# A change to a kernel

A Trainium2 kernel in Tile. Each change is traced through the code before it is run; then its result is given, and at the end why.

## The inputs

From the reference program:

~~~python
D_MODEL = 2048
BATCH = 1
SEQ = 256
DEPTH = 2
GRID_W = 64
CTX_LEN = 256
EPS = 1e-6
NA_HEADS = 8
NA_HEAD_DIM = 128
WIN_R = 8
WIN_C = 16
MLA_HEADS = 8
MLA_Q_RANK = 512
MLA_KV_RANK = 512
MLA_NOPE_DIM = 128
MLA_ROPE_DIM = 64
MLA_V_DIM = 128
MLA_SCALE = (MLA_NOPE_DIM + MLA_ROPE_DIM) ** -0.5
Q_BLOCK = 128
ROPE_BASE = 10000.0
DN_QK_HEADS = 16
DN_V_HEADS = 32
DN_K_DIM = 128
DN_V_DIM = 128
CONV_K = 5
CHUNK = 64
NA_WIDTH = NA_HEADS * NA_HEAD_DIM
MLA_WIDTH = MLA_HEADS * MLA_V_DIM
AB_MIX_WIDTH = NA_WIDTH + MLA_WIDTH
AB_SPLITS = (NA_WIDTH, NA_WIDTH, NA_WIDTH, MLA_Q_RANK, MLA_KV_RANK, MLA_ROPE_DIM, AB_MIX_WIDTH)
AB_IN_WIDTH = sum(AB_SPLITS)
DN_QK_WIDTH = DN_QK_HEADS * DN_K_DIM
DN_MIX_WIDTH = DN_V_HEADS * DN_V_DIM
DN_CONV_WIDTH = 2 * DN_QK_WIDTH + DN_MIX_WIDTH
DN_SPLITS = (DN_CONV_WIDTH, DN_MIX_WIDTH, 2 * DN_V_HEADS, 2 * DN_V_HEADS)
DN_IN_WIDTH = sum(DN_SPLITS)
F32 = jnp.float32
kernel_name = 'hybrid_na_mla_gdn_prefix_trunk'
def setup_inputs(seed: int = 0) -> dict:
    key = jax.random.key(seed)
    ks = iter(jax.random.split(key, 32))
    nrm = lambda shape, scale: jax.random.normal(next(ks), shape, F32) * scale
    ne, no = (DEPTH + 1) // 2, DEPTH // 2
    d = D_MODEL
    dt = jnp.exp(jax.random.uniform(next(ks), (no, 2, DN_V_HEADS), F32, minval=float(np.log(1e-3)), maxval=float(np.log(1e-1))))
    return {
        'x': nrm((BATCH, SEQ, d), 1.0),
        'c': nrm((BATCH, d), 1.0),
        'ctx': nrm((BATCH, CTX_LEN, d), 1.0),
        'c_ctx': nrm((d,), 1.0),
        'ab_w_mod': nrm((ne, d, 3 * d), d ** -0.5),
        'ab_b_mod': nrm((ne, 3 * d), 0.02),
        'ab_norm': 1.0 + nrm((ne, d), 0.1),
        'ab_w_in': nrm((ne, d, AB_IN_WIDTH), d ** -0.5),
        'ab_rpb': nrm((ne, NA_HEADS, 2 * WIN_R - 1, 2 * WIN_C - 1), 0.5),
        'ab_q_norm': 1.0 + nrm((ne, MLA_Q_RANK), 0.1),
        'ab_w_qb': nrm((ne, MLA_Q_RANK, MLA_HEADS * (MLA_NOPE_DIM + MLA_ROPE_DIM)), MLA_Q_RANK ** -0.5),
        'ab_kv_norm': 1.0 + nrm((ne, MLA_KV_RANK), 0.1),
        'ab_w_kvb': nrm((ne, MLA_KV_RANK, MLA_HEADS * (MLA_NOPE_DIM + MLA_V_DIM)), MLA_KV_RANK ** -0.5),
        'ab_w_out': nrm((ne, AB_MIX_WIDTH, d), AB_MIX_WIDTH ** -0.5),
        'dn_w_mod': nrm((no, d, 3 * d), d ** -0.5),
        'dn_b_mod': nrm((no, 3 * d), 0.02),
        'dn_norm': 1.0 + nrm((no, d), 0.1),
        'dn_w_in': nrm((no, d, DN_IN_WIDTH), d ** -0.5),
        'dn_conv': nrm((no, CONV_K, DN_CONV_WIDTH), CONV_K ** -0.5),
        'dn_a_log': jnp.log(jax.random.uniform(next(ks), (no, 2, DN_V_HEADS), F32, minval=1.0, maxval=16.0)),
        'dn_dt_bias': dt + jnp.log(-jnp.expm1(-dt)),
        'dn_o_norm': 1.0 + nrm((no, DN_V_DIM), 0.1),
        'dn_w_out': nrm((no, DN_MIX_WIDTH, d), DN_MIX_WIDTH ** -0.5),
        'final_norm': 1.0 + nrm((d,), 0.1),
    }
def setup_inputs(seed=0):
    import zlib
    import numpy as np
    out = dict(_drawn_inputs(seed))
    spreads = {}
    factors = {'ab_b_mod': 3.918,
     'ab_q_norm': 8.0,
     'ab_kv_norm': 4.017,
     'ab_rpb': 3.858,
     'dn_b_mod': 4.105}
    for name, (base, spread) in spreads.items():
        noise = np.random.default_rng([zlib.crc32(name.encode()), seed]).standard_normal(out[name].shape)
        drawn = base * np.exp(spread * noise) if base else spread * noise
        out[name] = __import__('jax').numpy.asarray(drawn.astype(out[name].dtype))
    for name, factor in factors.items():
        out[name] = (out[name] * factor).astype(out[name].dtype)
    return out
~~~

## The kernel

This version passes the check below. Parts that the changes do not touch are left out, as marked.

~~~python
import math
from contextlib import ExitStack, nullcontext
import concourse.bass as bass
import concourse.tile as tile
from concourse import mybir
from concourse._compat import with_exitstack
F32 = mybir.dt.float32
F32R = mybir.dt.float32r
AF = mybir.ActivationFunctionType
ALU = mybir.AluOpType
AX = mybir.AxisListType
PSUM = bass.MemoryType.PSUM
D = 2048
KT = 16
S = 256
T = 512
EPS = 1e-6
NA_SCALE = 128 ** -0.5
MLA_SCALE = 192 ** -0.5
NEG = -1.0e30
@with_exitstack
def trunk_kernel(ctx: ExitStack, tc: tile.TileContext, g):
    nc = tc.nc
    V, A, PE, P = nc.vector, nc.scalar, nc.tensor, nc.gpsimd
    const = ctx.enter_context(tc.tile_pool(name="const", bufs=1))
    wp = ctx.enter_context(tc.tile_pool(name="wp", bufs=2))
    big = ctx.enter_context(tc.tile_pool(name="big", bufs=1))
    dram = ctx.enter_context(tc.tile_pool(name="dram", bufs=1, space=bass.MemoryType.DRAM))
    mmp = ctx.enter_context(tc.tile_pool(name="mmp", bufs=2, space=PSUM))
    def mm_tile():
        return mmp.tile([128, T], F32, name="mm", tag="mm")
    def scratch(name, shape):
        return dram.tile(shape, F32, name=name, tag=name)
    def cst(name, shape, src=None):
        t = const.tile(shape, F32, name=name, tag=name)
        if src is not None:
            nc.scalar.dma_start(t, src)
        return t
    cc = cst("cc", [128, KT, 2], g["cond"])
    ident = cst("ident", [128, 128], g["ident"])
    ones = cst("ones", [128, 128])
    V.memset(ones, 1.0)
    half = cst("half", [128, 4])
    V.memset(half, -0.5)
    root = cst("root", [128, 4])
    V.memset(root, 0.5)
    epsv = cst("epsv", [128, 4])
    V.memset(epsv, EPS)
    vecs = cst("vecs", [128, 16 * 3 + 8 + 48 * 2 + 1], g["vecs"])
    ab_gain, dn_gain, f_gain = vecs[:, 0:16], vecs[:, 16:32], vecs[:, 32:48]
    q_gain, kv_gain = vecs[:, 48:52], vecs[:, 52:56]
    ab_bmod, dn_bmod = vecs[:, 56:104], vecs[:, 104:152]
    o_gain = vecs[:, 152:153]
    mods = [cst(f"mod{l}", [128, 48, 2]) for l in range(2)]
    Am = [cst(f"Am{l}", [128, KT, 2]) for l in range(2)]
    def load_raw(src, n=1024):
        raw = wp.tile([128, 1024], F32, name="raw", tag="raw", bufs=4)
        nc.sync.dma_start(raw[:, :n], src)
        return raw
    def split(raw, m=1024):
        hi = wp.tile([128, 1024], F32R, name="whi", tag="whi", bufs=3)
        lo = wp.tile([128, 1024], F32R, name="wlo", tag="wlo", bufs=3)
        A.copy(hi[:, :m], raw[:, :m])
        V.tensor_tensor(lo[:, :m], raw[:, :m], hi[:, :m].bitcast(F32), op=ALU.subtract)
        return hi, lo
    def load_split(src, n=2048):
        return [split(load_raw(src[:, c:min(n, c + 1024)], min(1024, n - c)), min(1024, n - c))
                for c in range(0, n, 1024)]
    def dense(ps, w, off, kt, xh, xl, k0=0, sl=slice(0, T), first=True, last=True):
        for k in range(kt):
            c = off + k * 128
            wh, wl = w[c // 1024]
            c = slice(c % 1024, c % 1024 + 128)
            PE.matmul(ps, wh[:, c], xh[:, k0 + k, sl], start=first and k == 0, stop=False)
            PE.matmul(ps, wh[:, c], xl[:, k0 + k, sl], start=False, stop=False)
            end = PE.matmul(ps, wl[:, c], xh[:, k0 + k, sl], start=False, stop=last and k == kt - 1)
        return end.ins
    def dense2(ps, w, off, kt, x, k0=0, first=True, last=True):
        p2 = ps.rearrange("p (c s) -> p c s", c=2)
        for k in range(kt):
            c = off + k * 128
            wh, wl = w[c // 1024]
            c = slice(c % 1024, c % 1024 + 128)
            start, stop = first and k == 0, last and k == kt - 1
            if stop:
                PE.matmul(p2[:, 0], wl[:, c], x[:, 0, k0 + k], start=False, stop=False)
            PE.matmul(p2, wh[:, c], x[:, :, k0 + k], start=start, stop=stop)
            if not stop:
                PE.matmul(p2[:, 0], wl[:, c], x[:, 0, k0 + k], start=False, stop=False)
    def sliced(wsrc, units, k0, n, xh, xl, pst, first, last):
        m = 128 * n
        raw = wp.tile([128, 1024], F32, name="raw", tag="raw", bufs=4)
        for e in range(2):
            nc.sync.dma_start(raw[:, m * e:m * e + m], wsrc[units[e]][:, 128 * k0:128 * k0 + m])
        w = split(raw, 2 * m)
        for e in range(2):
            dense(pst[e], [w], m * e, n, xh, xl, k0=k0, first=first, last=last)
    mod_loads = []
    def adaln(l, ps, pm, tp, order, bufs=3, after=None):
        wm, bmod, gain = ((g["ab_wm"], ab_bmod, ab_gain), (g["dn_wm"], dn_bmod, dn_gain))[l]
        for f0, n in order:
            ch, m = f0 // 4, 128 * n
            pmod = ps.tile([128, 512], F32, name="pmod", tag=pm[0], bufs=1)
            for kg in range(4):
# ... lines 105 to 107 left out
                if half == 0:
                    raw = [tp.tile([128, 1024], F32, name="mraw", tag="mraw", bufs=bufs) for _ in range(4 * m // w)]
# ... lines 110 to 121 left out
            acc = tp.tile([128, 512], F32, name="macc", tag="mraw", bufs=bufs)
            V.tensor_copy(acc[:, :m], pmod[:, :m])
            pt = ps.tile([128, 4, 128], F32, name="pmt", tag=pm[1], bufs=1)
# ... lines 125 to 135 left out
    def adaln_lanes(l, ps, pm, tp, chunks, after=None):
        wm, bmod, gain = ((g["ab_wm"], ab_bmod, ab_gain), (g["dn_wm"], dn_bmod, dn_gain))[l]
        for ch in chunks:
            acc = tp.tile([128, 2, 512], F32, name="lacc", tag="lacc", bufs=1)
            for kg in range(4):
                for i in range(2):
                    raw = tp.tile([128, 2, 512], F32, name="mraw", tag="mraw", bufs=3)
                    with tc.issue_after(after) if after else nullcontext():
                        nc.sync.dma_start(raw, wm[ch, kg].rearrange("p (q c) -> p q c", q=4)[:, 2 * i:2 * i + 2])
                    for q in range(2):
                        k = 4 * kg + 2 * i + q
                        for s in range(2):
                            if k == 0:
                                V.tensor_scalar(acc[:, s], raw[:, q], cond[:, k, s:s + 1], None, op0=ALU.mult)
                            else:
                                V.scalar_tensor_tensor(acc[:, s], raw[:, q], cond[:, k, s:s + 1], acc[:, s],
                                                       op0=ALU.mult, op1=ALU.add)
                    if i == 0 or kg < 3:
                        yield
            pt = ps.tile([128, 4, 2], F32, name="pml", tag=pm, bufs=1)
            for j in range(4):
                for s in range(2):
                    PE.matmul(pt[:, j, s:s + 1], acc[:, s, j * 128:j * 128 + 128], ones[:, 0:1], start=True, stop=True)
            f = slice(4 * ch, 4 * ch + 4)
            md = mods[l][:, f]
            V.tensor_tensor(md, pt, bmod[:, f].unsqueeze(2).broadcast_to([128, 4, 2]), op=ALU.add)
            if 4 <= ch < 8:
                f = slice(4 * ch - 16, 4 * ch - 12)
                V.tensor_scalar(Am[l][:, f], md, 1.0, None, op0=ALU.add)
                V.tensor_tensor(Am[l][:, f], Am[l][:, f], gain[:, f].unsqueeze(2).broadcast_to([128, 4, 2]), op=ALU.mult)
            yield
    def steps(it, n=1000):
        for _ in range(n):
            if next(it, it) is it:
                break
    def rstd_bcast(squares, nb, dim, ps, tag, tp, sq_tag="sq"):
        ss = ps.tile([128, 4], F32, name="ss", tag=tag, bufs=1)
        for tb in range(nb):
            for i, t in enumerate(squares[tb]):
                PE.matmul(ss[:, tb:tb + 1], t, ones[:, 0:1], start=i == 0, stop=i == len(squares[tb]) - 1)
        ms = tp.tile([128, 4], F32, name="ms", tag="ms")
        V.tensor_scalar(ms[:, :nb], ss[:, :nb], 1.0 / dim, EPS, op0=ALU.mult, op1=ALU.add)
        rs = tp.tile([128, 4], F32, name="rs", tag="rs")
        P.tensor_tensor(rs[:, :nb], ms[:, :nb], half[:, :nb], op=ALU.pow)
        dg = tp.tile([128, 4, 128], F32, name="dg", tag=sq_tag)
        rb = ps.tile([128, 512], F32, name="rb", tag=tag, bufs=1)
        for tb in range(nb):
            V.tensor_scalar(dg[:, tb], ident, rs[:, tb:tb + 1], None, op0=ALU.mult)
            PE.matmul(rb[:, tb * 128:(tb + 1) * 128], ones, dg[:, tb], start=True, stop=True)
        return rb
    def blocks_of(*tiles, n=T):
        return [[t[:, c:c + 128] for t in tiles] for c in range(0, n, 128)]
    def add_squares(acc, srcs, first, tp, n=T, sq_tag="sq", last=False):
        sq = acc if first else tp.tile([128, T], F32, name="sq", tag=sq_tag)
        m = n // len(srcs)
        for i, x in enumerate(srcs):
            A.activation(sq[:, i * m:(i + 1) * m], x, AF.Square)
        if not first and not last:
            V.tensor_tensor(acc[:, :n], acc[:, :n], sq[:, :n], op=ALU.add)
        return sq
    def modulate(l, src, rb, hh, hl, tp, ks=range(KT)):
        for k in ks:
            h = tp.tile([128, T], F32, name="mh", tag="mh", bufs=3)
# ... lines 199 to 210 left out
    def parts_tile(name):
        return big.tile([128, 2, KT, T], F32R, name=name, tag="hx")
    hx = parts_tile("hx")
    hh, hl = hx[:, 0], hx[:, 1]
    x1d = scratch("x1d", [128, KT, S])
    wab = g["ab_w"]
    abx = tc.alloc_tile_pool(name="abx", bufs=1)
    cond = abx.tile([128, KT, 32], F32, name="cond", tag="cond")
    xA = abx.tile([128, KT, S], F32, name="xA", tag="xA")
    xB = abx.tile([128, KT, S], F32, name="xB", tag="xB")
    NS, NP, MB = 16, 4, 7
    TR = 2
    with tc.tile_pool(name="s0", bufs=2) as tp, tc.tile_pool(name="s0p", bufs=1, space=PSUM) as ps:
        V.memset(cond, 0.0)
        A.activation(cond[:, :, 0:2], cc, AF.Silu)
        xs = ((xA, g["xT"]), (xB, g["cT"]))
        for j in range(0, KT, 4):
            for x, src in xs:
                nc.sync.dma_start(x[:, j:j + 4], src[:, j:j + 4])
        xq = tp.tile([128, 6, 4, S], F32, name="xq", tag="zs", bufs=1)
        sums = [xq[:, 0], xq[:, 1]]
        for j in range(0, KT, 4):
            for i, (x, _) in enumerate(xs):
                sq = xq[:, i if j == 0 else 2 + (j // 2 + i) % 4]
                A.activation(sq, x[:, j:j + 4], AF.Square)
                if j > 0:
                    V.tensor_tensor(sums[i], sums[i], sq, op=ALU.add)
        for t in sums:
            V.tensor_tensor(t[:, 0:2], t[:, 0:2], t[:, 2:4], op=ALU.add)
            V.tensor_tensor(t[:, 0], t[:, 0], t[:, 1], op=ALU.add)
        rb = rstd_bcast([b for t in sums for b in blocks_of(t[:, 0], n=S)], 4, D, ps, "pz3", tp)
        rbs = tp.tile([128, T], F32, name="rbs", tag="rbs", bufs=1)
        V.tensor_copy(rbs, rb)
        pz = [ps.tile([128, T], F32, name=f"pz{i}", tag=f"pz{i}") for i in range(NP)]
        zs = tp.tile([128, NS - NP, T], F32, name="zs", tag="zs", bufs=1)
        GROUPS = [(0, 1), (1, 1), (2, 2),(4,2),(6,2), (8, 4), (12, 4)]
        def mods_of(j):
            k0, n = GROUPS[j]
            return adaln(0, ps, ("pmod", "aux"), tp, [(k0, n), (16 + k0, n)], bufs=MB)
        def modulate_of(j, r=rbs):
            k0, n = GROUPS[j]
            modulate(0, lambda k, s: (xA, xB)[s][:, k], r, hh, hl, tp, range(k0, k0 + n))
# ... lines 253 to 270 left out
        go = [abx.tile([128, KT, S], F32, name="goA", tag="xA"), abx.tile([128, KT, S], F32, name="goB", tag="xB")]
# ... lines 272 to 275 left out
    with tc.tile_pool(name="ab", bufs=2, reuse_waits="tile") as tp, \
            tc.tile_pool(name="abp", bufs=2, space=PSUM, reuse_waits="tile") as ps:
        u, last_mm = NS, None
        mr = tc.alloc_tile_pool(name="mr", bufs=2)
        def later(pool, parts, after=None):
            for l, chunks, lanes in parts:
                if lanes:
                    yield from adaln_lanes(l, ps, "pm", pool, chunks, after)
                else:
                    yield from adaln(l, ps, ("pm", "pm"), pool, [(4 * ch, 4) for ch in chunks], after=after)
        ahead, pace = later(mr, ((0, range(8, 12), 1), (1, (0, 1), 1))), 1
        def unit(xh, xl, src=None):
            nonlocal u, last_mm
            if src is None:
                src = wab[u]
                u += 1
            p = mm_tile()
            for c in range(0, 2048, 1024):
                last_mm = dense(p, load_split(src[:, c:c + 1024], 1024), 0, 8, xh, xl, k0=c // 128, first=c == 0, last=c > 0)
                steps(ahead, pace)
            return p
# ... lines 297 to 300 left out
        def parts(src, name, n=T, scale=1.0, pool=None, bufs=1):
            t = (pool or tp).tile([128, 2, n], F32R, name=name, tag=name, bufs=bufs)
            both(t[:, 0], t[:, 1], src, scale)
            return t
        def both(hi, lo, src, scale=1.0):
            if scale == 1.0:
                A.copy(hi, src)
                V.tensor_tensor(lo, src, hi.bitcast(F32), op=ALU.subtract)
            else:
                A.mul(hi, src, scale)
                V.scalar_tensor_tensor(lo, src, scale, hi.bitcast(F32), op0=ALU.mult, op1=ALU.subtract)
        def product(ps, a, b, first, last):
            for i, (x, y) in enumerate(((0, 0), (0, 1), (1, 0))):
                PE.matmul(ps, a(x), b(y), start=first and i == 0, stop=last and i == 2)
        def attend(qT, kT, vT, h, bias=None, rope=None):
            pv = ps.tile([128, 4, 128], F32, name="pv", tag="tr", bufs=TR)
            for b in range(4):
                PE.transpose(pv[:, b], vT[:, b * 128:(b + 1) * 128], ident)
            vt = parts(pv.rearrange("p b d -> p (b d)"), "vt")
            po = ps.tile([128, T], F32, name="po", tag="st", bufs=1)
            for s in range(2):
                nk = 4 if s == 0 else 2
                c0 = 0 if s == 0 else S
                N = nk * 128
                PT = tp.tile([128, 2, 4, S], F32R, name="PT", tag="PT", bufs=1)
                for qb in range(2):
                    q0 = s * S + qb * 128
                    sp = ps.tile([128, T], F32, name="sp", tag="sp")
                    product(sp[:, :N], lambda i: qT[:, i, q0:q0 + 128], lambda i: kT[:, i, c0:T], True, rope is None)
                    if rope is not None:
                        qr, kr = rope
                        product(sp[:, :N], lambda i: qr[i][:, q0:q0 + 128], lambda i: kr[i][:, c0:T], False, True)
                    if s == 0 and bias is not None:
                        V.tensor_tensor(sp[:, :S], sp[:, :S], bias[:, qb], op=ALU.add)
                    mx = tp.tile([128, 1], F32, name="mx", tag="mx")
                    V.tensor_reduce(mx, sp[:, :N], axis=AX.X, op=ALU.max, negate=True)
                    pr = tp.tile([128, T], F32, name="pr", tag="pr")
                    sm = tp.tile([128, 1], F32, name="sm", tag="sm")
                    A.activation(pr[:, :N], sp[:, :N], AF.Exp, bias=mx, accum_out=sm)
                    rc = tp.tile([128, 1], F32, name="rc", tag="rc")
                    V.reciprocal(rc, sm)
                    V.tensor_scalar(pr[:, :N], pr[:, :N], rc, None, op0=ALU.mult)
                    pt = ps.tile([128, 4, 128], F32, name="pt", tag="tr", bufs=TR)
                    for b in range(nk):
                        PE.transpose(pt[:, b], pr[:, b * 128:(b + 1) * 128], ident)
                    qs = slice(qb * 128, (qb + 1) * 128)
                    both(PT[:, 0, :nk, qs], PT[:, 1, :nk, qs], pt[:, :nk])
                for b in range(nk):
                    c = (b if s == 0 else 2 + b) * 128
                    product(po[:, s * S:(s + 1) * S], lambda i: vt[:, i, c:c + 128], lambda i: PT[:, i, b],
                            b == 0, b == nk - 1)
                V.tensor_tensor(go[s][:, h], po[:, s * S:(s + 1) * S], go[s][:, h], op=ALU.mult)
        def keep(p, name):
            t = tp.tile([128, T], F32, name=name, tag=name, bufs=1)
            A.copy(t, p)
            return t
        def na_head(h):
            bias = tp.tile([128, 2, S], F32, name="bias", tag="bias")
            nc.sync.dma_start(bias, g["rpb"][h])
            qT = parts(unit(hh, hl), "qT", scale=NA_SCALE)
            kT = parts(unit(hh, hl), "kT")
            vT = keep(unit(hh, hl), "vT")
            return qT, kT, vT, h, bias
# ... lines 364 to 368 left out
        cr = tc.alloc_tile_pool(name="cr", bufs=1, reuse_waits="tile")
        craw = cr.tile([128, 8, T], F32, name="craw", tag="craw")
        rbl = []
        rbl2 = tp.tile([128, 2, T], F32, name="rbl", tag="vt", bufs=1)
# ... lines 373 to 381 left out
        rt = tp.tile([128, 2 * S + 128], F32, name="ropet", tag="ropet", bufs=1)
        nc.scalar.dma_start(rt, g["ropet"])
        cosT, sinT, perm = rt[:, :S], rt[:, S:2 * S], rt[:, 2 * S:]
        def roped(p, scale, parts_of):
            out = tp.tile([128, T], F32, name="rope", tag="rope", bufs=1)
# ... lines 387 to 390 left out
            pp = ps.tile([128, S], F32, name="pp", tag="tr", bufs=TR)
            PE.matmul(pp, perm, out[:, :S], start=True, stop=True)
            t = tp.tile([128, S], F32, name="rtmp", tag="mtmp")
            V.tensor_tensor(t, pp, sinT, op=ALU.mult)
            V.tensor_tensor(out[:, :S], out[:, :S], cosT, op=ALU.mult)
            V.tensor_tensor(out[:, :S], out[:, :S], t, op=ALU.add)
            for r, hi, lo in parts_of:
                both(hi, lo, out[r])
        kr = tp.tile([128, 2, T], F32R, name="kr", tag="kr", bufs=1)
        roped(krp, 1.0, [(slice(0, 128), kr[:, 0], kr[:, 1])])
        na7 = na_head(7)
        cx = parts_tile("cx")
        ch, qr = cx[:, 0], cx[:, 1]
        for i, gain in enumerate((q_gain, kv_gain)):
            for k in range(4):
                j = 4 * i + k
                V.scalar_tensor_tensor(craw[:, j], craw[:, j], gain[:, k:k + 1], rbl[i], op0=ALU.mult, op1=ALU.mult)
                A.copy(ch[:, j], craw[:, j])
                V.tensor_tensor(ch[:, 8 + j], craw[:, j], ch[:, j].bitcast(F32), op=ALU.subtract)
        cr.release()
        mr = tc.alloc_tile_pool(name="mr2", bufs=2, reuse_waits="tile")
        ahead = later(mr, ((1, (2, 3, 8), 0),))
        rows = slice(0, 64), slice(64, 128)
        attend(*na7)
        w = load_split(g["ab_wqr"])
        for j in range(4):
            p = mm_tile()
            dense(p, w, j * 512, 4, ch, ch[:, 8:])
            for e in range(2):
                A.activation(qr[rows[1 - e], 4 * j + 2 * e:4 * j + 2 * e + 2],
                             ones[rows[1 - e], 0:1].unsqueeze(2).broadcast_to([64, 2, T]), AF.Copy, scale=0.0)
            roped(p, MLA_SCALE, [(rows[e], *[qr[rows[e], 4 * j + 2 * e + i] for i in range(2)]) for e in range(2)])
        for h in range(8):
            w = load_split(g["ab_wb"][h], 1536)
            o = []
            for j, (k0, name, sc) in enumerate(((0, "qT", MLA_SCALE), (4, "kT", 1.0), (4, "vT", 1.0))):
                p = mm_tile()
                last_mm = dense(p, w, j * 512, 4, ch, ch[:, 8:], k0)
                o.append(keep(p, name) if name == "vT" else parts(p, name, scale=sc))
            steps(ahead, 1)
            attend(*o, 8 + h, None, ([qr[:, 2 * h + i] for i in range(2)], [kr[:, i] for i in range(2)]))
        steps(ahead)
        steps(later(mr, ((1, (9,), 0),), last_mm))
        pace = 0
        gx = parts_tile("gx")
        gh, gl = gx[:, 0], gx[:, 1]
        for k in range(KT):
            for s in range(2):
                sl = slice(s * S, (s + 1) * S)
                A.copy(gh[:, k, sl], go[s][:, k])
                V.tensor_tensor(gl[:, k, sl], go[s][:, k], gh[:, k, sl].bitcast(F32), op=ALU.subtract)
        x1 = [abx.tile([128, KT, S], F32, name="x1A", tag="xA"), abx.tile([128, KT, S], F32, name="x1B", tag="xB")]
        qacc = tp.tile([128, T], F32, name="qacc", tag="rope", bufs=1)
        for j in range(KT):
            xr = tp.tile([128, T], F32, name="xr", tag="pr")
# ... lines 446 to 448 left out
            if j == 0:
                ahead, pace = later(mr, ((1, (4, 5, 6, 7), 1),), last_mm), 1
            for s in range(2):
                sl = slice(s * S, (s + 1) * S)
# ... lines 453 to 458 left out
        ahead = later(mr, ((1, (10, 11), 0),), last_mm)
# ... lines 460 to 466 left out
    dnp = ctx.enter_context(tc.tile_pool(name="dnp", bufs=1, reuse_waits="tile"))
    def dcst(name, shape, src=None):
        t = dnp.tile(shape, F32, name=name, tag=name)
        if src is not None:
            nc.sync.dma_start(t, src)
        return t
    side = dnp.tile([128, 3, 64], F32R, name="side", tag="side")
    idr = dnp.tile([128, 128], F32R, name="idr", tag="idr")
# ... lines 475 to 479 left out
    DW = g["dn_w"]
    U_BA, U_K, U_Q, U_Z, U_V = 0, 1, 17, 33, 65
# ... lines 482 to 487 left out
    def dunit(u, sl):
        w = load_split(DW[u])
        p = mm_tile()
        n = sl.stop - sl.start
        dense(p[:, :n], w, 0, KT, hh, hl, sl=sl)
        return p[:, :n]
    turn = {}
    def alt(name, shape):
        turn[name] = 1 - turn.get(name, 1)
        return vp.tile(shape, F32, name=name, tag=f"{name}{turn[name]}", bufs=1)
    def conv_begin(p, ch, out, x):
        x = x[:, :p.shape[-1]]
        A.copy(x, p)
        A.activation(out, p, AF.Copy, scale=taps[:, ch, 2:3])
        return x
    def conv_taps(x, ch, out, which):
        p3 = x.rearrange("p (s t) -> p s t", t=S)
        o3 = out.rearrange("p (s t) -> p s t", t=S)
        for t in which:
            d = t - 2
            i0, i1 = max(0, -d), S - max(0, d)
            V.scalar_tensor_tensor(o3[:, :, i0:i1], p3[:, :, i0 + d:i1 + d], taps[:, ch, t:t + 1], o3[:, :, i0:i1],
                                   op0=ALU.mult, op1=ALU.add)
    def pair(t):
        return slice(0, 4, 3) if t == 0 else slice(1, 3)
    def tile_act(dst, src, func, halves):
        for st in range(dst.shape[-1] // 128):
            d, c = dst[:, st * 128:(st + 1) * 128], src[:, st // 2 * S:st // 2 * S + S]
            if halves:
                A.activation(d.rearrange("p (b h i) -> p b h i", b=2, h=2),
                             c.rearrange("p (c b i) -> p b c i", c=4, b=2)[:, :, pair(st % 2)], func)
            else:
                A.activation(d.rearrange("p (h i) -> p h i", h=2),
                             c.rearrange("p (c i) -> p c i", c=4)[:, pair(st % 2)], func)
    def by_pair(dst, src):
        A.copy(dst.rearrange("p s (h b i) -> p s b h i", h=2, b=2), src.rearrange("p s (b h i) -> p s b h i", b=2, h=2))
    def by_chunk(dst, src):
        for b in range(2):
            for h in range(2):
                nc.sync.dma_start(dst[64 * h + 32 * b:64 * h + 32 * b + 32], src[quad(b, h)])
    def quad(b, h):
        q = 2 * b + h
        return slice(32 * q, 32 * q + 32)
    FULL, XS = slice(0, T), slice(0, S)
    vp = ctx.enter_context(tc.tile_pool(name="vp", bufs=2, reuse_waits="tile"))
    def conv_silu(u, sl, ch, halves):
        return conv_of(dunit(u, sl), ch, halves)
    def conv_of(p, ch, halves):
        n = p.shape[-1]
        acc = vp.tile([128, T], F32, name="acc", tag="acc")[:, :n]
        conv_taps(conv_begin(p, ch, acc, alt("cin", [128, T])), ch, acc, (1, 3, 0, 4))
        ac2 = alt("ac2", [128, T])[:, :n]
        tile_act(ac2, acc, AF.Silu, halves)
        return ac2
    v_of, x_of, xp_of = {}, {}, {}
    def project(u, p):
        for i in range(p.shape[-1] // 128):
            x = x_of[u].rearrange("p (c i) -> p c i", c=4)[:, pair(i % 2)]
            V.scalar_tensor_tensor(x, p[:, i * 128:i * 128 + 128].rearrange("p (h i) -> p h i", h=2),
                                   mods[1][:, 32 + u, 0:1], x, op0=ALU.mult, op1=ALU.add)
    with tc.tile_pool(name="dn", bufs=2, reuse_waits="tile") as tp, \
            tc.tile_pool(name="dnps", bufs=2, space=PSUM, reuse_waits="tile") as ps:
        gst = tp.tile([128, 2, 16, 4, 2], F32, name="gst", tag="QKm", bufs=1)
        km = tp.tile([128, 1024], F32, name="km", tag="kq0", bufs=1)
        bst = km[:, 0:256].rearrange("p (u a k s h) -> p u a k s h", u=8, a=2, k=2, s=4)
        kinv, knorm = [km[:, c:c + 64].rearrange("p (k s) -> p k s", s=4) for c in (256, 320)]
        vnorm = tp.tile([128, 16, 4], F32, name="vnorm", tag="vnorm", bufs=1)
        qeps = tp.tile([128, 16, 2], F32, name="qeps", tag="qeps", bufs=1)
        cons = tp.tile([128, 1792], F32, name="cons", tag="sp", bufs=1)[:, :1600]
        nc.sync.dma_start(cons, g["dnc"])
        ch = cons[:, 0:768].rearrange("p (a n) -> p a n", a=6)
# ... lines 559 to 562 left out
        bg = vp.tile([128, T], F32, name="bg", tag="acc")
        t1 = vp.tile([128, T], F32, name="t1", tag="acc")
        t2 = tp.tile([128, T], F32, name="t2", tag="rhs")
        nea = tp.tile([128, 1], F32, name="nea", tag="nea", bufs=1)
        hi = slice(64, 128)
        A.activation(bg[:64], p[:64], AF.Sigmoid)
        A.activation(t1[hi], p[hi], AF.Identity, bias=ad[hi, 1:2])
        A.activation(t2[hi], t1[hi], AF.Abs)
        A.activation(t2[hi], t2[hi], AF.Exp, scale=-1.0)
        A.activation(t2[hi], t2[hi], AF.Ln, bias=1.0)
        V.scalar_tensor_tensor(t1[hi], t1[hi], 0.0, t2[hi], op0=ALU.max, op1=ALU.add)
        A.activation(nea[hi], ad[hi, 0:1], AF.Exp)
        V.tensor_scalar(bg[hi], t1[hi], nea[hi], -1.0, op0=ALU.mult, op1=ALU.mult)
        pb = ps.tile([128, 4, 128], F32, name="pb", tag="ks")
        bgp = alt("ac2", [128, T])
        tile_act(bgp, bg, AF.Copy, True)
        for st in range(4):
# ... lines 580 to 586 left out
        pgt = ps.tile([128, 2, 128], F32, name="pgt", tag="ks")
        for d in range(2):
            PE.matmul(pgt[:, d], gfl[:, d], cum[:, d], start=True, stop=True)
        gts = tp.tile([128, 2, 2, 128], F32R, name="gts", tag="X", bufs=1)
        gcol = [tp.tile([128, 8, 64], F32R, name=f"gcol{d}", tag="rhs") for d in range(2)]
        grow = [tp.tile([128, 2, 128], F32R, name=f"grow{d}", tag=f"ghl{d}", bufs=1) for d in range(2)]
# ... lines 593 to 599 left out
        def load_sums(kh):
            for d in range(2):
                src = sums[d][8 * kh:8 * kh + 8]
                for h in range(2):
                    nc.sync.dma_start(grow[d][32:48, kh % 2].bitcast(F32).rearrange("r (b h i) -> r h b i", b=2, h=2)[:, h],
                                      src.rearrange("u (x h b i) -> (u x) h b i", x=2, h=2, b=2)[:, h])
                nc.sync.dma_start(gcol[d][0:4].bitcast(F32), src.rearrange("u (r i) -> r u i", r=4))
        for d in range(2):
            pg = ps.tile([128, 4, 128], F32, name="pg", tag="ks")
# ... lines 609 to 618 left out
        def head(kh):
            sg, k2 = kh // 2, kh % 2
            nrm = tp.tile([128, 4], F32, name="nrm", tag="nrm")
# ... lines 622 to 626 left out
            pt = ps.tile([128, 4, 128], F32, name="ptk", tag="ks")
            for st in range(4):
                PE.transpose(pt[:, st], ack[:, st * 128:(st + 1) * 128], ident)
            junk = tp.tile([128, 128], F32, name="junk", tag="qtok", bufs=1)
# ... lines 631 to 636 left out
            ss = ps.tile([128, 2], F32, name="qss", tag="tr", bufs=1)
# ... lines 638 to 640 left out
            sp = tp.tile([128, 1792], F32, name="sp", tag="sp", bufs=1)
            kq = sp[:, 0:768].rearrange("p (s t) -> p s t", s=6)
            ktok = sp[:, 768:1280].rearrange("p (s t) -> p s t", s=4)
            AT = sp[:, 1280:1792].rearrange("p (a t h i) -> p a t h i", a=2, t=2, h=2)
# ... lines 645 to 652 left out
            for d, c, n in ((0, 0, 4), (1, 2, 4), (1, 1, 2)):
                pd = ps.tile([128, 512], F32, name="pd", tag="xu")[:, :128 * n].rearrange("p (u i) -> p u i", i=64)
                PE.matmul(pd, idr, side[:, c].unsqueeze(1).broadcast_to([128, 2 * n, 64]), start=True, stop=False)
                PE.matmul(pd, grow[d][:, kh % 2], gcol[d][:, :2 * n], start=False, stop=True)
                DTs.append(tp.tile([128, n, 2, 64], F32, name="DT", tag="DT") if n == 4 else
                           tp.tile([128, n, 2, 64], F32, name="DTo", tag="DTo", bufs=1))
                A.activation(DTs[-1].rearrange("p s h i -> p (s h) i"), pd, AF.Exp, scale=-1.0 if c == 2 else 1.0)
            yield
            if k2 == 0:
                NTs[sg] = tp.tile([128, 2, 2, 4, 2, 64], F32, name="NT", tag=f"NT{sg % 3}", bufs=1)
            kk = ps.tile([128, 4, 128], F32, name="kk", tag="kk", bufs=1)
# ... lines 664 to 679 left out
        def inverse(sg):
            NTu = NTs[sg].rearrange("p a k s h i -> p (a k s h) i")
            U = tp.tile([128, 2, 32, 64], F32, name="U", tag="U", bufs=1)
            X = tp.tile([128, 32, 32], F32, name="X", tag="X", bufs=1)
            L = tp.tile([128, 32, 32], F32, name="L", tag="L", bufs=1)
# ... lines 685 to 691 left out
            bt = tp.tile([128, 2, 8, 2], F32, name="bt", tag="bt", bufs=1)
# ... lines 693 to 695 left out
            bv = tp.tile([128, 32], F32, name="bv", tag="bv", bufs=1)
# ... lines 697 to 699 left out
            for k in range(31):
                rows, cols = slice(k + 1, 32), slice(0, k + 1)
                n, m = 31 - k, k + 1
                o = tp.tile([128, 16 * 16], F32, name="outer", tag="outer")[:, :n * m].rearrange("p (n m) -> p n m", n=n)
# ... lines 704 to 713 left out
            def left(d):
                px = ps.tile([128, 16, 32], F32, name="px", tag="xu")
                for u in range(16):
                    for h in range(2):
                        r1, r2 = quad(0, h), quad(1, h)
                        PE.matmul(px[r2, u], NTu[r1, 16 * d + u, hi], U[r1, 1, 16 * d + u, lo], start=True, stop=True,
                                  tile_position=(r1.start, r2.start))
                Xs = tp.tile([128, 16, 32], F32, name="Xs", tag="Xs")
                A.mul(Xs[64:128], px[64:128], -1.0)
                return Xs
# ... lines 724 to 727 left out
            pu = [ps.tile([128, 16, 32], F32, name="pu", tag="xu") for _ in range(2)]
# ... lines 729 to 746 left out
        ZH = 13
        def zunits(kh):
            zt = tp.tile([128, 2, S], F32, name="zt", tag="zt", bufs=1)
            for j in range(2):
                tile_act(zt[:, j], dunit(U_Z + 2 * kh + j, XS), AF.Silu, False)
                yield
            nc.sync.dma_start(spz[kh], zt)
        def mix(main, filler, n):
            for i, _ in enumerate(main):
                if i % n == n - 1:
                    next(filler, None)
        def chain(*parts):
            for p in parts:
                yield from p
# ... lines 761 to 774 left out
        def v_tiles(kh):
            if kh < 3:
                room[kh] = V_AT(kh)
            vx = room[kh % 3]
            vc = tp.tile([128, 512], F32, name="vc", tag="rhs")
            v_of[kh] = [t.rearrange("p (t e v) -> p t e v", t=2, e=2) for t in (vx, vc)]
            return v_of[kh]
        def v_store(kh, j, pv):
            for st, t in enumerate(v_of[kh]):
                for i in range(2):
                    A.activation(t[:, i, j], pv[:, 2 * st + i], AF.Copy, scale=vnorm[:, kh, 2 * st + i:2 * st + i + 1])
        def values(kh):
            v_tiles(kh)
            for j in range(2):
                ac2 = conv_silu(U_V + 2 * kh + j, FULL, 32 + 2 * kh + j, False)
                pv = ps.tile([128, 4, 128], F32, name="pvv", tag="tr", bufs=1)
                for st in range(4):
                    PE.transpose(pv[:, st], ac2[:, st * 128:(st + 1) * 128], ident)
                v_store(kh, j, pv)
                yield
        def V_AT(k):
            if k == 2:
                return tp.tile([128, 512], F32, name="vx2", tag="zt", bufs=1)
            if k == 0:
                room["a"] = tp.tile([128, 2048], F32, name="ra", tag="NT2", bufs=1)
            return room["a"][:, 512 * k:512 * k + 512]
        room = {}
# ... lines 802 to 820 left out
        FS = [(0, 0), (1, 0), (1, 1), (0, 1)]
        class Head:
            pass
        def cut(t, i, shape):
            n = math.prod(shape)
            v = t[:, i * n:i * n + n]
            return v.rearrange("p (a b c) -> p a b c", a=shape[0], b=shape[1]) if len(shape) == 3 else \
                v.rearrange("p (a b) -> p a b", a=shape[0])
        def pair_of(at, shape):
            return [cut(room[t], i, shape) for t, i in at]
        for n, tag, size in (("b", "NT0", 2048), ("c", "NT1", 2048), ("e", "U", 4096), ("f", "sp", 1792), ("g", "kq0", 1024),
                             ("h", "DTo", 256)):
            room[n] = tp.tile([128, size], F32, name="r" + n, tag=tag, bufs=1)
        B, Q = [2, 4, 128], [2, 2, 128]
# ... lines 835 to 838 left out
        kq = [pair_of((("g", 0), ("g", 1)), [4, 128]),
              [tp.tile([128, 2, 128], F32, name="kq1", tag=t, bufs=1) for t in ("QKm", "qtok")]]
        kt = [pair_of((("f", 4), ("f", 5)), [2, 128]),
              [tp.tile([128, 2, 128], F32, name="kt1", tag=t, bufs=1) for t in ("ghl0", "ghl1")]]
# ... lines 843 to 845 left out
        Rs = vp.tile([128, T], F32, name="R", tag="cin1", bufs=1)
        Rs = [cut(Rs, i, [2, 128]) for i in range(2)]
        vh = vp.tile([128, T], F32R, name="vh", tag="ac21", bufs=1)
        vss = [[cut(vh, i, [2, 128]), tp.tile([128, 2, 128], F32R, name="vl", tag="outer")] for i in range(2)]
        tail_e = room["e"][:, 3072:].rearrange("p (a b) -> p a b", a=4)
        ksp = tp.tile([128, 2, 2, 2, 128], F32R, name="ksp", tag="X", bufs=1)
        vns = pair_of((("f", 6), ("h", 0)), [2, 128])
        def blocks(dst, src):
            nc.sync.dma_start(dst[0:64, :, :, 0:64], src[0:64])
            for a in range(2):
                nc.sync.dma_start(dst[64:128, a, :, 64:128], src[64:128, 1 - a])
        def load(kh, s):
            o = Head()
            o.s, o.kh = s, kh
            n = 4 if s == 0 else 2
            o.kq, o.kt = kq[s][kh % 2], kt[s][kh % 2]
            nc.sync.dma_start(o.kq, spk[kh][:, 512 * s:512 * s + 128 * n].rearrange("p (s t) -> p s t", t=128))
            nc.sync.dma_start(o.kt, spt[kh][:, 256 * s:256 * s + 256].rearrange("p (s t) -> p s t", t=128))
            u0 = (kh % 2) * 8 + s * 4
            o.ub = zb[s][kh % 2]
            blocks(o.ub, spu[kh // 2][:, :, u0:u0 + 4])
            if s == 0:
                o.ab = zb[2][kh % 2]
                blocks(o.ab, spt[kh][:, 512:1024].rearrange("p (a u i) -> p a u i", a=2, i=64))
                o.ot = ots[kh % 2]
            return o
        def split_keys(o):
            h, l = ksp[:, o.s, 0], ksp[:, o.s, 1]
            A.copy(h, o.kt)
            P.tensor_tensor(l, o.kt, h.bitcast(F32), op=ALU.subtract)
        def step(o, n):
# ... lines 877 to 881 left out
            R = o.v[:, t]
            if n == 0:
                split_keys(o)
            pks = ps.tile([128, 4, 128], F32, name="pks", tag=("xu", "kk")[s], bufs=2 - s)
            if not first:
# ... lines 887 to 891 left out
                R = Rs[s]
# ... lines 893 to 899 left out
            ptr = ps.tile([128, 4, 128], F32, name="ptr", tag="ks")
# ... lines 901 to 914 left out
            if not last:
                p0 = pks[:, 2:4] if s == 1 else ps.tile([128, 2, 128], F32, name="psu", tag="xu")
# ... lines 917 to 940 left out
        ngain = tp.tile([128, 1], F32, name="ngain", tag="ngain", bufs=1)
        V.tensor_scalar(ngain, o_gain, -1.0, None, op0=ALU.mult)
        def finish(o):
            ot = o.ot
            nrm = tp.tile([128, 4], F32, name="nrm", tag="nrm")
            rn = tp.tile([128, 4], F32, name="rn", tag="rn")
# ... lines 947 to 956 left out
            of = ot.rearrange("p t h v -> p (t h) v")
            V.tensor_tensor(of, of, rn.unsqueeze(2).broadcast_to([128, 4, 128]), op=ALU.mult)
            yield
            po = ps.tile([128, 2, 2, 128], F32, name="pot", tag="tr", bufs=1)
# ... lines 961 to 968 left out
        NE = 8
        W = [DW[u][:, c:c + 1024] for u in range(U_V + 2, U_V + 32) for c in (0, 1024)]
        NV = len(W)
        wo_order = [(u, c) for u in range(NE) for c in range(3)]
        W += [g["dn_wo"][u][:, 1024 * c:1024 * c + 1024] for u, c in wo_order]
        raws, wt = [], []
        def hi():
            j = len(wt)
            if j < len(W):
                while len(raws) < min(len(W), j + 3):
                    raws.append(load_raw(W[len(raws)]))
                h = wp.tile([128, 1024], F32R, name="whi", tag="whi", bufs=3)
                A.copy(h, raws[j])
                wt.append([h])
        def lo():
            j = len(wt) - 1
            if len(wt[j]) == 1:
                h = wt[j][0]
                w = wp.tile([128, 1024], F32R, name="wlo", tag="wlo", bufs=3)
                V.tensor_tensor(w, raws[j], h.bitcast(F32), op=ALU.subtract)
                wt[j].append(w)
        def tile_mm(p, j, k0, xh, xl, sl, first, last):
            for k in range(8):
                if sl is XS:
                    dense2(p, [tuple(wt[j])], 128 * k, 1, gx, k0=k0 + k, first=first and k == 0, last=last and k == 7)
                    yield
                    continue
                dense(p, [tuple(wt[j])], 128 * k, 1, xh, xl, k0=k0 + k, sl=sl, first=first and k == 0, last=last and k == 7)
                yield
        class Unit:
            pass
        def nothing():
            return iter(())
        vq = []
        def value_unit(q):
            o = Unit()
            o.kh, o.j = 1 + q // 2, q % 2
            o.ch = 32 + 2 * o.kh + o.j
            o.p = mm_tile()
            if o.j == 0:
                v_tiles(o.kh)
            return o
        def take(it, n):
            for _ in range(n):
                if next(it, it) is it:
                    return
# ... lines 1015 to 1017 left out
        def gate(k, n, go=None):
            if go is None:
                go = (tp.tile([128, 4, S], F32, name="gin", tag="L", bufs=1) if k // 4 % 2 else tail_e)[:, :n]
                nc.sync.dma_start(go, god[:, k:k + n])
            A.copy(gh[:, k:k + n], go)
            P.tensor_tensor(gl[:, k:k + n], go, gh[:, k:k + n].bitcast(F32), op=ALU.subtract)
        def residual(u, p):
            if u % 2 == 0:
                xo = vp.tile([128, 2, S], F32, name="xo", tag=("acc", "acc", "ac20", "cin0")[u // 2], bufs=(2, 2, 1, 1)[u // 2])
                nc.sync.dma_start(xo, x1d[:, u:u + 2])
                xp_of[u // 2] = xo
                for e in range(2):
                    x_of[u + e] = xo[:, e]
            project(u, p)
        def early():
            done = None
            for i, (u, c) in enumerate(wo_order):
                if c == 0:
                    p = mm_tile()
                for k, _ in enumerate(tile_mm(p, NV + i, 8 * c, gh, gl, XS, c == 0, c == 2)):
                    if done and k == 4:
                        residual(*done)
                        done = None
                    yield
                if c == 2:
                    done = u, p
            residual(*done)
        cs, xs, fins = {}, {}, {}
        cs[0] = load(0, 1)
        order = tc.manual_schedule(engines={mybir.EngineType.PE, mybir.EngineType.DVE, mybir.EngineType.Activation})
        order.__enter__()
# ... lines 1049 to 1051 left out
        GATES = {56: (0, 4, 8), 57: (12, 16), 58: (20,), 66: (24,)}
        LAG = 6
        fins = nothing()
        for st in range(-2, 64 + LAG):
            i, n = st // 4, st % 4
            j, m = (st - LAG) // 4, (st - LAG) % 4
            if n == 0 and i < 16:
                cs[i].v = v_of[i][1]
                cs[i].St = tp.tile([128, 2, 2, 128], F32, name="St", tag=("DT", "DT", "Xs")[i % 3])
                if i < 15:
                    cs[i + 1] = load(i + 1, 1)
            if m == 0:
                if -1 <= j < 15:
                    xs[j + 1] = load(j + 1, 0)
                    xs[j + 1].v, xs[j + 1].St = v_of[j + 1][0], cs[j + 1].St
                if j >= 0:
# ... lines 1068 to 1071 left out
            X = step(xs[j], m) if j >= 0 else nothing()
            C = step(cs[i], n) if 0 <= i < 16 else nothing()
# ... lines 1074 to 1082 left out
            if prev is not None and st % 2 == 0:
                acc = vp.tile([128, T], F32, name="acc", tag="acc")
                x = conv_begin(prev.p, prev.ch, acc, vp.tile([128, T], F32, name="cin", tag="cin0", bufs=1))
            elif prev is not None:
                ac2 = vp.tile([128, T], F32, name="ac2", tag="ac20", bufs=1)
# ... lines 1088 to 1102 left out
            if prev is not None and st % 2 == 1:
                pv = ps.tile([128, 4, 128], F32, name="pvv", tag="tr", bufs=1)
# ... lines 1105 to 1117 left out
            take(X, 1)
            if x is not None and prev is not None and st % 2 == 0:
                conv_taps(x, prev.ch, acc, (0, 4))
            if m == 2:
                take(fins, 1)
            if vals and st % 2 == 1:
                prev = cur
            for k in GATES.get(st, ()):
# ... lines 1126 to 1134 left out
        xo = tp.tile([128, KT - NE, S], F32, name="xr", tag="NT2", bufs=1)
        nc.sync.dma_start(xo, x1d[:, NE:])
        for u in range(NE, KT):
            x_of[u] = xo[:, u - NE]
            xp_of[u // 2] = xo[:, u // 2 * 2 - NE:u // 2 * 2 - NE + 2]
        qacc = tp.tile([128, T], F32, name="qacc", tag="DT")
        i = 0
        for u in [v for e in range(KT - NE) for v in (e, NE + e)]:
            k0 = 24 if u < NE else 0
            w = load_split(g["dn_wo"][u][:, 128 * k0:], 4096 - 128 * k0)
            p = mm_tile() if i % 2 else ps.tile([128, T], F32, name="mm2", tag="ks")
# ... lines 1146 to 1159 left out
def _layout(inputs):
# ... lines 1161 to 1163 left out
    def fm(a):
        return np.ascontiguousarray(a.T.reshape(-1, 128, a.shape[0]).transpose(1, 0, 2))
    def units(w, kt=None):
        K, C = w.shape
        return np.ascontiguousarray(w.reshape(K // 128, 128, C // 128, 128).transpose(2, 1, 0, 3)).reshape(C // 128, 128, K)
    def vec(v):
        return v.reshape(-1, 128).T
    r["xT"], r["cT"] = fm(f("x")[0]), fm(f("ctx")[0])
    cond = np.empty((128, KT, 2), np.float32)
# ... lines 1173 to 1238 left out
def _program(arrays):
    import concourse.bacc as _bacc
    import concourse.tile as _tile
    nc = _bacc.Bacc("TRN2", target_bir_lowering=False, num_devices=1)
    g = {n: nc.dram_tensor(n, a.shape, F32, kind="ExternalInput").ap() for n, a in arrays.items()}
    g["out"] = nc.dram_tensor("out", (128, KT, S), F32, kind="ExternalOutput").ap()
    with _tile.TileContext(nc, schedule_with_timeline_sim=True) as tc:
        trunk_kernel(tc, g)
    return nc
def kernel(**inputs):
    import numpy as np
    from concourse.bass_utils import run_bass_kernel_spmd as _run
    arrays = _layout(inputs)
    nc = _program(arrays)
    r = _run(nc, [arrays], core_ids=[0])
    o = np.asarray(r.results[0]["out"])
    return np.ascontiguousarray(o.transpose(2, 1, 0)).reshape(1, S, D)
~~~

## The check

Each version is built for the chip and then run in the instruction-level simulator with its race detector on. The run must end, and the outputs must be finite and agree with the reference within bounds. A version can fail by a data race, a semaphore race, a deadlock, NaN or inf, wrong values, a read of memory that it has not written, or a refusal by the build. The simulator fills memory that was never written with NaN and refuses most reads of bytes that still belong to an earlier tile. Tile gives a tile its slot at its first write; tiles of one tag take their slots in the order in which the code first writes them, while other ready work may be reordered; a deadlock over slots is found when the kernel is built.

## Change 1, to the kernel above

~~~diff
--- before.py
+++ after.py
@@ -52,6 +52,7 @@
     ab_bmod, dn_bmod = vecs[:, 56:104], vecs[:, 104:152]
     o_gain = vecs[:, 152:153]
     mods = [cst(f"mod{l}", [128, 48, 2]) for l in range(2)]
+    cond1 = cst("cond1", [128, KT, 1])
     Am = [cst(f"Am{l}", [128, KT, 2]) for l in range(2)]
     def load_raw(src, n=1024):
         raw = wp.tile([128, 1024], F32, name="raw", tag="raw", bufs=4)
@@ -164,6 +165,33 @@
                 V.tensor_scalar(Am[l][:, f], md, 1.0, None, op0=ALU.add)
                 V.tensor_tensor(Am[l][:, f], Am[l][:, f], gain[:, f].unsqueeze(2).broadcast_to([128, 4, 2]), op=ALU.mult)
             yield
+    def lanes(l, chunks, acc_of, cnd, n, pt_of):
+        wm, bmod = ((g["ab_wm"], ab_bmod), (g["dn_wm"], dn_bmod))[l]
+        tiles = [(ch, t) for ch in chunks for t in range(8)]
+        load = lambda ch, t: load_raw(wm[ch, t // 2][:, t % 2 * 1024:t % 2 * 1024 + 1024])
+        ahead = load(*tiles[0])
+        yield
+        for i, (ch, t) in enumerate(tiles):
+            raw, ahead = ahead, load(*tiles[i + 1]) if i + 1 < len(tiles) else None
+            if t == 0:
+                acc = acc_of(ch)
+            for q in range(2):
+                k = 2 * t + q
+                for e in range(n):
+                    x = raw[:, 512 * q:512 * q + 512]
+                    if k == 0:
+                        V.tensor_scalar(acc[e], x, cnd[:, k, e:e + 1], None, op0=ALU.mult)
+                    else:
+                        V.scalar_tensor_tensor(acc[e], x, cnd[:, k, e:e + 1], acc[e], op0=ALU.mult, op1=ALU.add)
+            yield
+            if t == 7:
+                pt = pt_of(n)
+                for j in range(4):
+                    for e in range(n):
+                        PE.matmul(pt[:, j, e:e + 1], acc[e][:, j * 128:j * 128 + 128], ones[:, 0:1], start=True, stop=True)
+                yield
+                f = slice(4 * ch, 4 * ch + 4)
+                V.tensor_tensor(mods[l][:, f, :n], pt, bmod[:, f].unsqueeze(2).broadcast_to([128, 4, n]), op=ALU.add)
     def steps(it, n=1000):
         for _ in range(n):
             if next(it, it) is it:
@@ -223,6 +251,7 @@
     with tc.tile_pool(name="s0", bufs=2) as tp, tc.tile_pool(name="s0p", bufs=1, space=PSUM) as ps:
         V.memset(cond, 0.0)
         A.activation(cond[:, :, 0:2], cc, AF.Silu)
+        A.copy(cond1, cond[:, :, 0:1])
         xs = ((xA, g["xT"]), (xB, g["cT"]))
         for j in range(0, KT, 4):
             for x, src in xs:
@@ -409,7 +438,7 @@
                 V.tensor_tensor(ch[:, 8 + j], craw[:, j], ch[:, j].bitcast(F32), op=ALU.subtract)
         cr.release()
         mr = tc.alloc_tile_pool(name="mr2", bufs=2, reuse_waits="tile")
-        ahead = later(mr, ((1, (2, 3, 8), 0),))
+        ahead = later(mr, ((1, (2, 3), 0),))
         rows = slice(0, 64), slice(64, 128)
         attend(*na7)
         w = load_split(g["ab_wqr"])
@@ -430,7 +459,6 @@
             steps(ahead, 1)
             attend(*o, 8 + h, None, ([qr[:, 2 * h + i] for i in range(2)], [kr[:, i] for i in range(2)]))
         steps(ahead)
-        steps(later(mr, ((1, (9,), 0),), last_mm))
         pace = 0
         gx = parts_tile("gx")
         gh, gl = gx[:, 0], gx[:, 1]
@@ -1051,6 +1079,8 @@
         outs = early()
         GATES = {56: (0, 4, 8), 57: (12, 16), 58: (20,), 66: (24,)}
         LAG = 6
+        gates = lanes(1, (8, 9), lambda ch: [room["e"][:, 3072 + 512 * (ch % 2):3584 + 512 * (ch % 2)]], cond1, 1,
+                      lambda n: ps.tile([128, 4, n], F32, name="pml", tag="tr", bufs=1))
         fins = nothing()
         for st in range(-2, 64 + LAG):
             i, n = st // 4, st % 4
@@ -1122,6 +1152,8 @@
                 take(fins, 1)
             if vals and st % 2 == 1:
                 prev = cur
+            if 4 <= st < 56:
+                next(gates, None)
             for k in GATES.get(st, ()):
                 gate(k, 4)
             if st == 68:
~~~

### Trace

1. The hunks in order.
 - `cond1 = cst("cond1", [128, KT, 1])`: a const tile, 64 bytes per partition.
 - `lanes(...)`: a generator using `load_raw` (tag `raw`, 4 slots), an accumulator and a PSUM tile from callbacks; it writes `mods[l][:, f, :n]`.
 - `A.copy(cond1, cond[:, :, 0:1])` in the s0 block.
 - `later(mr, ((1, (2, 3), 0),))`: chunk 8 leaves `adaln`.
 - The `steps(later(mr, ((1, (9,), 0),), last_mm))` line is gone.
 - `gates = lanes(1, (8, 9), ...)`: accumulators in `room["e"][:, 3072:4096]`, and PSUM tile `pml` with tag `tr`, `bufs=1`.
 - `if 4 <= st < 56: next(gates, None)`, after `prev = cur` and before the `GATES` loop.

2. Is `cond1` written before it is read? `cond` is written by Silu, then copied in the same block. The reads come in the DN loop, and const lives throughout, so its slot outlives `abx`. A `[128,1]` fp32 slice is a legal scalar operand. Closed.

3. Does the arithmetic match `adaln_lanes`? There `wm[ch, kg]` is 4 blocks of 512 columns, and `k = 4*kg + 2*i + q`. In `lanes`, t=0 reads kg 0, columns 0:1024, k=0,1. At t=5, kg=2, columns 1024:2048, k=10,11, and 4*2+2*1+q gives 10,11. At t=7, k=14,15. k=0 overwrites the accumulator, so no unwritten bytes are read. Chunks 8 and 9 are outside `4 <= ch < 8`, so no `Am` is due. The sum uses `acc.T @ ones[:, 0:1]`, the same as the lanes form. The values hold.

4. Who reads mods columns 32..39? `project` reads `mods[1][:, 32 + u, 0:1]`, column 0 only, for u below 8 in `early`. The printed `project` reads no column 1, and the output keeps only x tokens. Lines 1146 to 1159 are left out. The generator needs 20 `next` calls (1 + 9 + 9, then one for the last add), and st 4..55 gives 52. `early` consumes weights after the 60 value tiles and gates from st 56, so the writes are earlier in code.

5. Is the accumulator space free? ch 8 takes 3072:3584 and ch 9 takes 3584:4096, which is exactly `tail_e`. The printed user of `tail_e` is `gate`, first called at st 56; the last accumulator read is well before. Other users of `room["e"]` sit in lines 835 to 845, partly left out; a `[2,4,128]` cut is 1024 wide, so indices 0..2 end at 3072. No printed line overlaps.

6. Does tag `raw` run out of its 4 slots? `hi` loads up to index j+2. After `hi` and `lo` of j, tiles j+1 and j+2 await readers. `lanes` holds its current tile and loads the next before reading the current: 2 + 2 = 4. At `hi` of the next j, live tiles are j, j+1 and one lanes tile, then j+2: again 4. This fits if `lo(j)` precedes the `next(gates)` in code; if `hi` were called with `lo` still due, the count would be 5 and the load could never start. The calls of `hi` and `lo` are in left-out lines, so no finding here, but there is no spare slot.

7. When is `pml` live? Trips: st 4 loads tile 0 and yields. st 5 does t=0; st 12 does t=7 and yields. st 13 resumes at `if t == 7`, takes `pt_of(n)`, issues 4 matmuls and yields. st 14 issues the `V.tensor_tensor` that reads `pt`, then falls into t=0 of chunk 9 in the same call. So chunk 9 runs t=0 at st 14 and t=7 at st 21. Its matmuls come at st 22, and its add at the end of st 23. The period is 9, which flips the parity.

8. Who else uses tag `tr`, one slot? `pv = ps.tile([128, 4, 128], F32, name="pvv", tag="tr", bufs=1)` under `if prev is not None and st % 2 == 1`, and `pot` in `finish`. For chunk 8, `pml` is written at the end of st 13, after that step's `pvv`, and read at st 14, where no `pvv` occurs. `pot` follows a yield in `finish`; the printed `take(fins, 1)` comes at m == 2, that is st % 4 == 0 with LAG 6, and st 14 has m = 0. Other takes are left out. On the printed lines chunk 8 closes.

9. Does chunk 9 close too? `pml` is written at the end of st 22. At st 23, which is odd, the code reaches `pvv` before `next(gates, None)`. `prev` is set then: there are 30 value units at two weight tiles each, NV=60, one unit per two steps, running well past st 23. So the first `pvv` transpose needs the only `tr` slot while the sole reader of `pml` stands later in code.

10. Could the reader simply go ahead? The loop is inside `tc.manual_schedule(engines={PE, DVE, Activation})`, which by its name and engine list keeps these engines in written order. The PE stops at the `pvv` transpose until the DVE add at the end of st 23. Between them in code lie `v_store` work in the left-out lines, which reads `pvv` on the Activation engine, then `take(X, 1)`, where X is `step(xs[4], 1)` (j = 17//4 = 4, m = 1). If any DVE instruction there needs a matmul behind the blocked transpose, the DVE cannot reach the add and the cycle closes. Under this written order, nothing behind the blocked transpose overtakes it on its engine.

11. Does such a DVE instruction exist? The body of `step` is partly left out, but it alternates PSUM tiles (`pks`, `ptr`, `psu`) with vector work on `R`, `Rs` and `St`. At m=1, the pieces taken after `pvv` would have to contain only vector work whose matmuls all precede `pvv` for the kernel to escape. That is possible but narrow.

12. Do the removed blocks take a needed wait with them? `last_mm` is still assigned and used by the later `later(...)` calls; `steps(ahead)` still drains chunks 2 and 3 before `pace = 0`. `mr` loses tiles only. Nothing depends on the removed order.

13. Weighing: the arithmetic, operands and accumulator space hold. The certain conflict is the single `tr` slot across st 22 and st 23, caused by a period of nine steps against a user every two; it becomes a cycle when the vector work of st 23 depends on PE work after `pvv`, which is likely. The `raw` tag is a second, less certain route to the same kind of stop. The forecast is a slot deadlock found at build; the escape is that st 23's vector work needs nothing behind the transpose.

Verdict before the run: it deadlocks (chance of passing: 27 in 100).

### Result

The version deadlocked.

~~~text
DeadlockException: Deadlock detected!
Tile xr_23635 (needed by I-23636, InstDMACopy from kernel.py::1168) is waiting for a slot of tag 'NT2' of pool 'dn' (bufs=1); all of that tag's slots are held by ra_16467.
Tile pvv_19097 (needed by I-19098, InstMatmult from kernel.py::1136) is waiting for a slot of tag 'tr' of pool 'dnps' (bufs=1); all of that tag's slots are held by pml_19044.
Tile raw_19368 (needed by I-19369, InstDMACopy from kernel.py::59) is waiting for a slot of tag 'raw' (without tag= or offset=, a tile's tag is its name) of pool 'wp' (bufs=4); all of that tag's slots are held by raw_18969, raw_19068, raw_19169, raw_19266.
If the tiles on a line above must be live at the same time, raise bufs= for their tag or give some of them another tag.
  line 1284, in kernel: nc = _program(arrays)
  line 1277, in _program: with _tile.TileContext(nc, schedule_with_timeline_sim=True) as tc:
~~~

## Trying a fix

Step 9 found it: `pml_19044` holds the one `tr` slot that `pvv_19097` needs. The `yield` between the `pt` matmuls and the add parts writer from reader. Pools `mmp` and `dnps` already fill eight banks, so the reader must come sooner instead of a new tag.

~~~diff
--- before.py
+++ after.py
@@ -190,5 +190,4 @@
                     for e in range(n):
                         PE.matmul(pt[:, j, e:e + 1], acc[e][:, j * 128:j * 128 + 128], ones[:, 0:1], start=True, stop=True)
-                yield
                 f = slice(4 * ch, 4 * ch + 4)
                 V.tensor_tensor(mods[l][:, f, :n], pt, bmod[:, f].unsqueeze(2).broadcast_to([128, 4, n]), op=ALU.add)
~~~

Matmuls and add now fall in one `next` call, at the ends of st 13 and st 21, after that step's `pvv`, so no later `tr` tile stands before the reader. The `raw` wait looks like a consequence: a blocked load there needs only readers that precede it. Left risks are left-out users of `tr`, such as a `pot` still unread at st 21, or of the end of `room["e"]`, and a left-out read of column 1 of the gates. Chance of passing: 83 in 100.

The patched version passed the check.

The run confirms that with add and matmuls in one call the build and simulation pass; the patched version was not run on a chip. The patch cures the fault and adds no order beyond need. It gives up the step of slack between `pt` matmuls and add. "must come sooner" is too strong: a `yield` moved from after the `pt` matmuls to in front of `pt = pt_of(n)` would also bring writer and reader together, by a later write. The forecast's risks at `pot`, `room["e"]` and column 1 were guesses at left-out lines.

## Why change 1 failed

The rule is that a one-slot tag passes on only after the last use of its tile, here the add's read of `pml`, so that last use must not wait, by data, by the order of its engine or in any other way, for the next tile's first write or for anything held behind it. Under manual order it is safe for the reader to stand in the code before that write. A reader that stands later is reached only if nothing ahead of it on its engine needs the blocked work. It comes from the message and the code's order. Before the change, `adaln_lanes` kept matmuls and add without a `yield` between them, and chunks 8 and 9 were done before this loop. The other waits in the message are likely consequences of the stopped engines.

On a chip. The build stops while the instructions are being ordered, so no program exists and nothing reaches a chip.

The trace in hindsight. The forecast was right, and by the right cause. Step 9 decided it and holds, with step 10 supplying the order that closes the cycle. Step 6 overstates one point: in the printed `hi`, `lo` and `lanes`, the readers of the four held raws do not need the fifth load, so that load would likely wait for one of them and not be stopped for good. The patched version passed with the prefetch of `hi` and `lanes` unchanged, which agrees with this but does not prove it, since the calls of `hi` and `lo` are left out. Steps 4, 5, 6, 8, 10 and 11 rested partly on left-out lines. The result settles the doubt of step 11 as to this stop, though not which vector instruction waits.

To carry over. When a generator is stepped from a loop whose engines are in manual order, look for each `yield` between a tile's write and its last reader when its tag has one slot and another user in that loop. Such a `yield` is harmless if no other user of the tag comes before the reader, or if the reader's engine can reach it without the blocked work. Count the trips for every chunk: here a period of nine against a user every two steps collides only on the second chunk.
